# A change to a kernel

A Trainium2 kernel in Tile. Each change is traced through the code before it is run; then its result is given, and at the end why.

## The inputs

From the reference program:

~~~python
D_MODEL = 1024
BATCH = 1
SEQ = 256
DEPTH = 2
GRID_W = 64
CTX_LEN = 256
HEAD_DIM = 64
N_MIXERS = 4
GROUP_W = D_MODEL // N_MIXERS
ROPE_THETA = 10000.0
EPS = 1e-6
NEG_INF = -1e30
SWA_HEADS = GROUP_W // HEAD_DIM
SWA_KV_HEADS = SWA_HEADS // 2
SWA_WINDOW = 128
SWA_BLOCK = 128
GDN_HEADS = GROUP_W // HEAD_DIM
GDN_DK = HEAD_DIM
GDN_DV = HEAD_DIM
GDN_CONV = 5
GDN_CHUNK = 64
MLA_HEADS = GROUP_W // HEAD_DIM
MLA_Q_RANK = D_MODEL // 4
MLA_KV_RANK = D_MODEL // 8
MLA_NOPE = HEAD_DIM
MLA_ROPE = HEAD_DIM // 2
MLA_V = HEAD_DIM
MLA_BLOCK = 128
RET_HEADS = GROUP_W // HEAD_DIM
RET_DK = HEAD_DIM
RET_DV = HEAD_DIM
RET_CHUNK = 64
D_FF = 7 * D_MODEL // 2
N_EXPERTS = 8
TOP_K = 2
D_IN = sum(PROJ_SIZES)
kernel_name = 'hybrid_parallel_head_diffusion_trunk'
~~~

The reference program's inputs, by name, type and shape:

~~~text
x: float32 [1, 256, 1024]
c: float32 [1, 1024]
ctx: float32 [1, 256, 1024]
c_ctx: float32 [1024]
w_mod: float32 [2, 1024, 6144]
b_mod: float32 [2, 6144]
norm1: float32 [2, 1024]
norm2: float32 [2, 1024]
w_in: float32 [2, 1024, 2992]
w_out: float32 [2, 1024, 1024]
swa_sink: float32 [2, 4]
gdn_conv: float32 [2, 5, 768]
gdn_a_log: float32 [2, 2, 4]
gdn_dt_bias: float32 [2, 2, 4]
gdn_norm: float32 [2, 64]
mla_q_norm: float32 [2, 256]
mla_kv_norm: float32 [2, 128]
mla_w_q_up: float32 [2, 256, 384]
mla_w_kv_up: float32 [2, 128, 512]
ret_log_decay: float32 [2, 2, 4]
ret_norm: float32 [2, 256]
ffn_w_gate: float32 [1, 1024, 3584]
ffn_w_up: float32 [1, 1024, 3584]
ffn_w_down: float32 [1, 3584, 1024]
moe_router: float32 [1, 1024, 8]
moe_w_gate: float32 [1, 8, 1024, 3584]
moe_w_up: float32 [1, 8, 1024, 3584]
moe_w_down: float32 [1, 8, 3584, 1024]
final_norm: float32 [1024]
~~~

## The kernel

This version passes the check below. Parts that the changes do not touch are left out, as marked.

~~~python
from contextlib import ExitStack
import numpy as np
import concourse.bacc
import concourse.bass as bass
import concourse.bass_utils
import concourse.tile as tile
from concourse import mybir
from concourse._compat import with_exitstack
F32 = mybir.dt.float32
F32R = mybir.dt.float32r
I32 = mybir.dt.int32
AF = mybir.ActivationFunctionType
OP = mybir.AluOpType
AX = mybir.AxisListType
PSUM = bass.MemoryType.PSUM
D = 1024
KD = 8
# ... lines 18 to 25 left out
ROWN = sum(n for _, n in ROWS)
COLS = (("norm1", 8), ("norm2", 8), ("b_mod", 48), ("mla_q_norm", 2), ("mla_kv_norm", 1), ("gdn_conv", 30))
COLN = sum(n for _, n in COLS)
# ... lines 29 to 32 left out
CSTN = sum(n for _, n in CST)
CST2N = sum(n for _, n in CST2)
def shape_constants():
# ... lines 36 to 52 left out
    for nm, rot in (("h", 64), ("m", 32)):
        nf = rot // 4
        inv = np.float32(10000.0) ** (-np.arange(nf, dtype=np.float32) / np.float32(nf))
# ... lines 56 to 59 left out
        sg = np.repeat(np.array([-1.0, 1.0, -1.0, 1.0]), nf)
# ... lines 61 to 64 left out
    return np.ascontiguousarray(np.concatenate([c[n] for n, _ in CST + CST2], 1).astype(np.float32))
# ... lines 66 to 70 left out
def tile_backbone(ctx: ExitStack, tc: tile.TileContext, x, ctxs, cT, w_mod, w_in, w_out, w_q_up, w_kv_up,
                  fg, fu, fd, router, mg, mu, md, rows, cols, cst, fnorm, out, dbg=None):
# ... lines 73 to 75 left out
    cp = ctx.enter_context(tc.tile_pool(name="cp", bufs=1))
    ct = cp.tile([128, KD, 2], F32, name="ct")
    nc.sync.dma_start(ct, cT)
    cs = cp.tile([128, CSTN], F32, name="cs")
    C = {}
# ... lines 81 to 99 left out
    sp = ctx.enter_context(tc.tile_pool(name="sp", bufs=2))
    hp = ctx.enter_context(tc.tile_pool(name="hp", bufs=1))
    px = ctx.enter_context(ExitStack())
    raw = px.enter_context(tc.tile_pool(name="raw", bufs=5))
    spl = px.enter_context(tc.tile_pool(name="spl", bufs=3))
    up = px.enter_context(tc.tile_pool(name="up", bufs=1))
    pp = px.enter_context(tc.tile_pool(name="pp", bufs=1, space=PSUM))
    lp = px.enter_context(tc.tile_pool(name="lp", bufs=1))
    kp = px.enter_context(tc.tile_pool(name="kp", bufs=1))
    mp = px.enter_context(tc.tile_pool(name="mp", bufs=1))
    class Thread:
        def __init__(self, psum, sbuf):
            self.psum, self.sbuf = psum, sbuf
        def ps(self, name="acc"):
            return pp.tile([128, 512], F32, name=name, tag=self.psum[0], bufs=self.psum[1])
# ... lines 115 to 127 stand in the diff
        return ap.rearrange("p (h d) -> p h d", h=h)
    def rsq(th, src, n):
        y = small(th, n, "rsq_y")
        t = small(th, n, "rsq_t")
        V.tensor_scalar(y.bitcast(I32), src.bitcast(I32), 1, None, op0=OP.logical_shift_right)
        V.tensor_scalar(y.bitcast(I32), y.bitcast(I32), -1, 0x5F3759DF, op0=OP.mult, op1=OP.add)
        for _ in range(3):
            V.tensor_tensor(t, y, y, op=OP.mult)
            V.scalar_tensor_tensor(t, t, -0.5, src, op0=OP.mult, op1=OP.mult)
            V.scalar_tensor_tensor(y, t, 1.5, y, op0=OP.add, op1=OP.mult)
        return y
    def mm3(o_ap, lhs, rhs, start, stop, skip=False):
        lh, ll = lhs
        rh, rl = rhs
# ... lines 142 to 148 stand in the diff
            for c0, c1 in ranges:
                nc.sync.dma_start(r[:, :, w:w + c1 - c0], w2d[r0 + a * 128:r0 + a * 128 + 256, c0:c1].rearrange(
                    "(k p) c -> p k c", p=128))
                w += c1 - c0
            for j in range(2):
                hi = spl.tile([128, 512], F32R, name="hi", tag="hi")
                lo = spl.tile([128, 512], F32R, name="lo", tag="lo")
                with soon():
# ... lines 157 to 164 stand in the diff
                              w2d[a * 128:a * 128 + 512, c0:c0 + 256].rearrange("(k p) c -> p k c", p=128))
            for j in range(2):
                hi = spl.tile([128, 512], F32R, name="hi", tag="hi")
                lo = spl.tile([128, 512], F32R, name="lo", tag="lo")
                with soon():
# ... lines 170 to 187 stand in the diff
            tsplit(hi, lo, src)
            self.t.append((hi, lo))
        def get(self, k, a=slice(0, 256)):
            o = (k % 2) * 256
            return tuple(x[:, o + a.start:o + a.stop] for x in self.t[k // 2])
    def silu2(dst, src, n):
        th = ST.sh("th", n)
        S.activation(th, src, AF.Tanh, scale=0.5)
        V.scalar_tensor_tensor(dst, th, 1.0, src, op0=OP.add, op1=OP.mult)
    dp_ = ctx.enter_context(tc.tile_pool(name="dp", bufs=1, space=bass.MemoryType.DRAM))
    gated = dp_.tile([8, 128], F32, name="gated")
    def dram(t, pat, off=0):
        t = t[:, :]
        return bass.AP(tensor=t.tensor, offset=t.offset + off, ap=[list(p) for p in pat])
    H = {}
    for s in "cx":
        for t in range(2):
            H[s, t] = hp.tile([128, D], F32, name=f"h_{s}{t}")
# ... lines 206 to 208 left out
    sct = cp.tile([128, KD, 32], F32, name="sct")
    V.memset(sct, 0.0)
    th0 = cp.tile([128, KD, 2], F32, name="th0")
    S.activation(th0, ct, AF.Tanh, scale=0.5)
    V.scalar_tensor_tensor(th0, th0, 1.0, ct, op0=OP.add, op1=OP.mult)
    V.tensor_scalar(sct[:, :, 0:2], th0, 0.5, None, op0=OP.mult)
    MOD = [cp.tile([128, 48, 2], F32, name=f"mod{l}") for l in range(2)]
    def mod_part(l, n, a, p, k0, k1):
        r = raw.tile([128, 2, 512], F32, name="raw", tag="raw")
        nc.sync.dma_start(r, w_mod[l, a * 256:(a + 1) * 256, n * 512:(n + 1) * 512].rearrange(
            "(k p) c -> p k c", p=128))
        for j in range(2):
            k = a * 2 + j
            for g in range(4):
                T.matmul(p[32 * g:32 * g + 32, 0:128], sct[:, k, :], r[:, j, g * 128:(g + 1) * 128],
                         start=k == k0, stop=k == k1, skip_group_check=True)
    def mod_out(l, n, row):
        q = ps("modc")
        T.transpose(q[:, 0:128], row, ident)
        V.tensor_tensor(MOD[l][:, 4 * n:4 * n + 4, :], hv(q[:, 0:128])[:, :, 0:2],
# ... lines 229 to 235 stand in the diff
                then()
            row = short("modrow", 128)
            S.copy(row, p[:, 0:128])
# ... lines 239 to 264 stand in the diff
    def gate_rows(scratch, col, factor, p, rr, dst):
        c = small(ST, 8, "gcol")
        V.tensor_scalar(c, col, factor, None, op0=OP.mult)
        T.transpose(p[0:8, 0:128], c, ident)
        V.tensor_copy(rr, p[0:8, 0:128])
        nc.sync.dma_start(scratch[:, :], rr)
        nc.sync.dma_start(dst, dram(scratch, [[0, 128], [1, D]]))
    def gate_tile(l, kind, s, factor, apart=False):
        need_mod(l, 2 * kind + 1)
        g = (mp if apart else lp).tile([128, D], F32, name="gate", tag="kvt" if apart else "gate")
        gate_rows(gated, modcol(l, kind, s), factor, ps("gatep"), short("gate8", 128)[0:8], g)
        return g
    def add_residual(s, t, cc, p, gt):
        with soon():
            tmp = short("rtmp")
            V.tensor_tensor(tmp, p, gt[:, cc], op=OP.mult)
            V.tensor_tensor(H[s, t][:, cc], H[s, t][:, cc], tmp, op=OP.add)
    def norm_rows(s):
        ss = small(ST, 4, "ss")
        for t in range(2):
            for n in range(2):
                junk = NT.sh("junk")
                S.activation(junk, H[s, t][:, n * 512:(n + 1) * 512], AF.Square,
                             accum_out=ss[:, n * 2 + t:n * 2 + t + 1])
        ms = small(ST, 2, "ms")
        V.tensor_tensor(ms, ss[:, 0:2], ss[:, 2:4], op=OP.add)
        V.tensor_scalar(ms, ms, 1.0 / D, EPS, op0=OP.mult, op1=OP.add)
        return rsq(ST, ms, 2)
    def scale_col(l, nm, kind, s):
        scl = small(ST, 8, "scl")
        for a in (slice(0, 4), slice(4, 8)):
# ... lines 296 to 308 stand in the diff
                V.tensor_scalar(hn[:, t * 256:(t + 1) * 256], H[s, t][:, k2 * 256:(k2 + 1) * 256], r[:, t:t + 1], None,
                                op0=OP.mult)
            p = ps("utp")
            for j in range(2):
                for t in range(2):
                    T.transpose(p[:, j * 256 + t * 128:j * 256 + t * 128 + 128],
                                hn[:, t * 256 + j * 128:t * 256 + (j + 1) * 128], ident)
            for j in range(2):
                k = 2 * k2 + j
                V.tensor_scalar(p[:, j * 256:(j + 1) * 256], p[:, j * 256:(j + 1) * 256], scl[:, k:k + 1],
                                sh[:, k:k + 1], op0=OP.mult, op1=OP.add)
            U.add(p)
        return U
    def rope(src, nh, t, kind, th=None):
# ... lines 323 to 326 left out
        th = th or ST
        t1 = hv(th.sh("rope1", n), nh)
        t2 = th.sh("rope2", n)
# ... lines 330 to 337 left out
    def put_mix(s, t, k0):
        if (s, t) not in MIX:
            MIX[s, t] = lp.tile([128, D], F32, name="mix", tag=f"mix{t}")
        return MIX[s, t][:, k0 * 128:k0 * 128 + 256]
    def attend(th, tp, s, t, score_fn, nk, v_fn, scale, sink, k0):
# ... lines 343 to 346 left out
        for h in range(4):
# ... lines 348 to 351 left out
            if sink is not None:
# ... lines 353 to 355 left out
            p = th.sh("p", nk)
            S.activation(p, sc, AF.Exp, bias=nms[:, c], scale=scale, accum_out=den[:, c])
            if sink is not None:
# ... lines 359 to 363 left out
            pt = tp.ps("pt")
            for kt in range(nk // 128):
                T.transpose(pt[:, kt * 128:(kt + 1) * 128], p[:, kt * 128:(kt + 1) * 128], ident)
            pT = tp.sh("pT", nk)
            S.copy(pT, pt[:, :nk])
            po = sc
            for kt in range(nk // 128):
                T.matmul(po[:, 0:64], pT[:, kt * 128:(kt + 1) * 128], v_fn(h, kt), start=kt == 0,
                         stop=kt == nk // 128 - 1)
            V.tensor_scalar(o[:, h * 64:(h + 1) * 64], po[:, 0:64], rd[:, c], None, op0=OP.mult)
    STA = {}
    def swa_in(s, full):
        if s == "c":
            STA["kT"] = kp.tile([128, 512], F32, name="kTa", tag="kTa")
            STA["v"] = kp.tile([128, 4, 128], F32, name="va", tag="va")
        kT, v = STA["kT"], STA["v"]
        off = 0 if s == "c" else 2
        if full:
            STA["qT"] = kp.tile([128, 2, 256], F32, name="qTa", tag="qTa")
        def use(t, src):
            ka = slice((off + t) * 128, (off + t + 1) * 128)
            if not full:
                S.copy(v[:, off + t, :], src[:, 128:256])
                k = short("k", 128)
                S.copy(k, src[:, 0:128])
                p = ps("qkt")
# ... lines 390 to 393 left out
            qk = short("qk", 384)
# ... lines 395 to 403 left out
            p = ps("qkt")
# ... lines 405 to 409 left out
    def swa(th, tp, l, s):
# ... lines 411 to 413 left out
        nk = 512 if s == "x" else 256
        for t in range(2):
            def score(h, t=t):
                g, r = divmod(h, 2)
                p = th.ps("sca")
                rr = slice(g * 64, g * 64 + 64)
                T.matmul(p[:, :nk], qT[rr, r, t * 128:(t + 1) * 128], kT[rr, :nk], start=True, stop=True)
# ... lines 421 to 424 left out
                return p[:, :nk]
            attend(th, tp, s, t, score, nk, lambda h, kt: v[:, kt, (h // 2) * 64:(h // 2) * 64 + 64], 0.125, nsink, 0)
    STC = {}
    def mla_in(l, s, full, c0):
        if s == "c":
            STC["kT"] = kp.tile([96, 4, 512], F32, name="kTm", tag="kTm")
            STC["v"] = kp.tile([128, 4, 256], F32, name="vm", tag="vm")
        kT, vm = STC["kT"], STC["v"]
        if full:
            STC["qT"] = kp.tile([96, 4, 256], F32, name="qTm", tag="qTm")
# ... lines 435 to 442 left out
        def use(t, src):
            if t == 0:
                load()
            n = c0 + 160
            cp_ = ST.sh("pm", n)
            S.copy(cp_, src[:, 0:n])
            return lambda: prep(t, cp_)
        def prep(t, src):
            wkv, wq = W["kv"], W.get("q")
            cq = src[:, 0:256] if full else None
            ckv, kr = src[:, c0:c0 + 128], src[:, c0 + 128:c0 + 160]
            ms = small(AT, 2, "mlams")
            junk = AT.sh("junk", 256)
# ... lines 456 to 463 left out
            cn = AT.sh("cn")
# ... lines 465 to 467 left out
            kk = hv(AT.sh("kk", 384))
# ... lines 469 to 473 left out
            p = AT.ps("cnt")
# ... lines 475 to 478 left out
            cT_ = AT.sh("cT", 384)
# ... lines 480 to 483 left out
            pkv = AT.ps("pkv")
# ... lines 485 to 488 left out
            pk = AT.ps("pk")
# ... lines 490 to 494 left out
            pq = AT.ps("pq")
# ... lines 496 to 498 left out
            qq = hv(AT.sh("qq", 384))
# ... lines 500 to 505 left out
            pq2 = AT.ps("pq2")
# ... lines 507 to 510 left out
    def mla(th, tp, s):
        qT, kT, vm = STC["qT"], STC["kT"], STC["v"]
        nk = 512 if s == "x" else 256
        for t in range(2):
            def score(h, t=t):
                p = th.ps("scm")
                T.matmul(p[:, :nk], qT[:, h, t * 128:(t + 1) * 128], kT[:, h, :nk], start=True, stop=True)
                return p[:, :nk]
            attend(th, tp, s, t, score, nk, lambda h, kt: vm[:, kt, h * 64:(h + 1) * 64], 96.0 ** -0.5, None, 4)
    STD = {}
    def ret_tables(l):
        lg = small(ST, 8, "lg")
        S.activation(lg, R[l]["ret_log_decay"], AF.Exp)
        V.tensor_scalar(lg, lg, -1.0, None, op0=OP.mult)
        d = short("dist", 384)
        G.iota(d, pattern=[[1, 384]], base=-128, channel_multiplier=-1, allow_small_or_imprecise_dtypes=True)
        TL = mp.tile([128, 4, 384], F32, name="TL", tag="TL")
        for h in range(4):
            dp, dm = short("dp", 384), short("dm", 384)
            V.tensor_scalar(dp, d, 0.0, None, op0=OP.max)
            V.tensor_scalar(dm, d, -1.0, 0.0, op0=OP.mult, op1=OP.max)
            S.activation(dp, dp, AF.Exp, scale=lg[:, h:h + 1])
            S.activation(dm, dm, AF.Exp, scale=lg[:, 4 + h:5 + h])
            V.scalar_tensor_tensor(dp, d, 0.0, dp, op0=OP.is_ge, op1=OP.mult)
            V.scalar_tensor_tensor(dm, d, 0.0, dm, op0=OP.is_le, op1=OP.mult)
            V.tensor_tensor(TL[:, h], dp, dm, op=OP.add)
            V.tensor_scalar(TL[:, h], TL[:, h], 0.125, None, op0=OP.mult)
        dk = mp.tile([128, 2, 4, 2], F32, name="dk", tag="dk")
        dq = mp.tile([128, 2, 4, 2], F32, name="dq", tag="dq")
        lgv = lg.rearrange("p (f h) -> p h f", f=2)
        for dst, (b0, m0), (b1, m1) in ((dk, (255, -1), (0, 1)), (dq, (1, 1), (256, -1))):
            ex = small(ST, 4, "ex")
            exv = ex.rearrange("p (t f) -> p t f", t=2)
            for f, (b, m) in enumerate(((b0, m0), (b1, m1))):
                for t in range(2):
                    G.iota(exv[:, t, f:f + 1], pattern=[[0, 1]], base=b + m * 128 * t, channel_multiplier=m,
                           allow_small_or_imprecise_dtypes=True)
            for t in range(2):
                V.tensor_tensor(dst[:, t], lgv, bc(exv[:, t], 1, 4), op=OP.mult)
            S.activation(dst, dst, AF.Exp)
        V.tensor_scalar(dk, dk, 0.125, None, op0=OP.mult)
        STD.update(TL=TL, dk=dk, dq=dq)
    def ret_in(s, full):
        if full:
            STD["kT"] = mp.tile([128, 2, 256], F32, name="kTr", tag="kTr")
            STD["v"] = mp.tile([128, 2, 256], F32, name="vret", tag="vret")
        if s == "c":
            STD["pS"] = AT.ps("retS")
            STD["S"] = mp.tile([128, 2, 128], F32, name="rS", tag="rS")
        def use(t, src):
            k = short("kr", 256)
            if s == "x":
                t1, t2 = rope(hv(src[:, 0:256]), 4, t, "h")
                V.tensor_tensor(hv(k), t1, t2, op=OP.add)
            else:
                S.copy(k, src[:, 0:256])
            if full:
                S.copy(STD["v"][:, t], src[:, 256:512])
                p = ps("krt")
                for j in range(2):
                    T.transpose(p[:, j * 128:(j + 1) * 128], k[:, j * 128:(j + 1) * 128], ident)
                S.copy(STD["kT"][:, :, t * 128:(t + 1) * 128], hv(p[:, 0:256], 2))
            if s == "c":
                dv = short("dv").rearrange("p (h f d) -> p h f d", h=4, f=2)
                for f in range(2):
                    V.tensor_tensor(dv[:, :, f, :], hv(src[:, 256:512]), bc(STD["dk"][:, t, :, f], 2, 64), op=OP.mult)
                for h in range(4):
                    j, b = divmod(h, 2)
                    T.matmul(STD["pS"][b * 64:b * 64 + 64, j * 128:(j + 1) * 128], k[:, h * 64:(h + 1) * 64],
                             dv[:, h].rearrange("p f d -> p (f d)"), start=t == 0 and j == 0, stop=t == 1,
                             skip_group_check=True)
                if t == 1:
                    S.copy(STD["S"], hv(STD["pS"][:, 0:256], 2))
        return use
    def ret_qg(s):
        STD["qT"] = mp.tile([128, 2, 256], F32, name="qTr", tag="qTr")
        STD["g"] = mp.tile([128, 2, 256], F32, name="gr", tag="gr")
        def use(t, src):
            q = short("qr", 256)
# ... lines 590 to 595 left out
            p = ps("qrt")
# ... lines 597 to 600 left out
    def gate_in(dst, src, normrow):
        g = short("g", 256)
        silu2(g, src, 256)
        V.scalar_tensor_tensor(hv(dst), hv(g), 0.5, normrow, op0=OP.mult, op1=OP.mult)
    def ret(th, s):
        qT, kT, v = STD["qT"], STD["kT"], STD["v"]
        po = th.ps("reto")
        for kt in range(2):
            pp = []
            for b in range(2):
                pb = th.ps("retsc")
# ... lines 612 to 615 left out
                w = th.sh("retp")
                V.tensor_tensor(hv(w, 2), hv(pb, 2), STD["TL"][:, b::2, 128 - 128 * kt:384 - 128 * kt], op=OP.mult)
                pp.append(w)
            for t in range(2):
                for h in range(4):
                    j, b = divmod(h, 2)
                    T.matmul(po[:, t * 256 + h * 64:t * 256 + h * 64 + 64],
                             pp[b][:, j * 256 + t * 128:j * 256 + t * 128 + 128], v[:, kt, h * 64:(h + 1) * 64],
                             start=kt == 0 and t == 0 and h == 0, stop=kt == 1, skip_group_check=True)
        oc = th.sh("oc")
        ov = hv(oc, 8)
        src = po
        if s == "x":
            for t in range(2):
                d = th.sh("inter").rearrange("p (b j f d) -> p b j f d", b=2, j=2, f=2)
                for b in range(2):
                    pi = th.ps("retx")
# ... lines 633 to 648 left out
    def gn_out(th, s, oc, g, k0):
        ov = hv(oc, 8)
        sq = th.sh("sq")
# ... lines 652 to 659 left out
    def layer_rows(l):
        STD["rn"] = hv(R[l]["ret_norm"])
        STB["gn"] = bc(R[l]["gdn_norm"], 1, 4)
        ea = mp.tile([128, 16], F32, name="ea", tag="ea")
        for t in range(2):
            S.activation(hv(ea, 2)[:, :, t * 4:t * 4 + 4], hv(R[l]["gdn_a_log"], 2), AF.Exp)
        STB["ea"] = ea
    STB = {}
# ... lines 668 to 675 left out
    DIRS = (("tri_f", "neg_f", "lv_f"), ("tri_r", "neg_r", "lv_r"))
    def conv(l, sq, f, src):
        cv = CL[l]["gdn_conv"][:, f * 5:f * 5 + 5]
        y = short("y", 256)
# ... lines 680 to 685 left out
    def gdn_gate(l, s, full):
        STB["ab"] = mp.tile([128, 2, 16], F32, name="ab", tag="ab")
        if full:
            STB["g"] = mp.tile([128, 2, 256], F32, name="gg", tag="gg")
# ... lines 690 to 698 left out
    def gdn_decay(l):
# ... lines 700 to 719 left out
        g = mp.tile([128, 2, 2, 4], F32, name="gdec", tag="gdec")
# ... lines 721 to 724 left out
        be = mp.tile([128, 16], F32, name="be", tag="be")
        S.activation(be, bb, AF.Exp, scale=-1.0)
        V.tensor_scalar(be, be, 1.0, None, op0=OP.add)
        V.reciprocal(be, be)
        pr = GT[1].ps("grow")
# ... lines 730 to 732 left out
        grow = hv(GT[1].sh("grow", 256)[0:8], 2)
        V.tensor_copy(grow, hv(pr[0:8, 0:256], 2))
        DQ.dma_start(dram(rowd, [[128, 8], [1024, 2], [1, 128]]), grow)
        pc = GT[0].ps("gcum")
# ... lines 737 to 740 left out
        gc = mp.tile([128, 16], F32, name="gc", tag="gc")
        V.tensor_copy(gc, pc[:, 0:16])
        el = mp.tile([128, 16], F32, name="el", tag="el")
        V.tensor_tensor(el, pc[:, 16:32], gc, op=OP.subtract)
        S.activation(el, el, AF.Exp)
        eg = mp.tile([128, 16], F32, name="eg", tag="eg")
        S.activation(eg, gc, AF.Exp)
        neg = mp.tile([128, 16], F32, name="neg", tag="neg")
# ... lines 749 to 751 left out
        et2 = mp.tile([128, 2, 2, 2], F32, name="et2", tag="et2")
# ... lines 753 to 758 left out
        for t in range(2):
            for d in range(2):
                ET = mp.tile([128, 512], F32, name="ET", tag=f"ET{d}", bufs=2)
# ... lines 762 to 769 left out
    def gdn(l, s, full):
        sq = STB["sq"]
        kv = mp.tile([128, 2, 512], F32, name="kvt", tag="kvt")
        ss = small(GT[0], 16, "gss")
        for t in range(2):
            jk = GT[t].sh("jk")
            pk = GT[t].ps("kvp")
# ... lines 777 to 781 left out
            if full:
                pq = GT[t].ps("qp")
# ... lines 784 to 794 left out
        if full:
            rq = mp.tile([128, 8], F32, name="rq", tag="rq")
            V.tensor_scalar(rq, rr[:, 0:8], 0.125, None, op0=OP.mult)
        bp = mp.tile([128, 2, 2, 4], F32, name="bp", tag="bp")
        rk2 = small(GT[0], 8, "rk2")
        V.tensor_tensor(rk2, rk, rk, op=OP.mult)
        V.tensor_tensor(bp, STB["be"].rearrange("p (t d h) -> p t d h", t=2, d=2), bc(hv(rk2, 2), 2, 2), op=OP.mult)
        bpe = mp.tile([128, 2, 2, 4], F32, name="bpe", tag="bpe")
# ... lines 803 to 808 left out
        for t in range(2):
            ts_ = slice(t * 128, t * 128 + 128)
            for d in range(2):
                sysA[t, d] = hv(mp.tile([128, 512], F32, name="A", tag=f"A{d}", bufs=2))
            for b in range(2):
                gq = GT[t].ps("gq")
                rows_ = slice(b * 64, b * 64 + 64)
                for j in range(2):
                    T.matmul(gq[:, j * 256:j * 256 + 128], sq[rows_, 2 + j, ts_], sq[rows_, 2 + j, ts_], start=True,
                             stop=True)
                    if full:
                        T.matmul(gq[:, j * 256 + 128:j * 256 + 256], sq[rows_, 2 + j, ts_], sq[rows_, j, ts_],
                                 start=True, stop=True)
                for d in range(2):
                    ET = att[t, d]
                    for j in range(2):
                        h = 2 * j + b
                        V.scalar_tensor_tensor(sysA[t, d][:, h], ET[:, h], bp[:, t, d, h:h + 1],
                                               gq[:, j * 256:j * 256 + 128], op0=OP.mult, op1=OP.mult)
                    if full:
                        V.tensor_tensor(ET[:, b::2, :], ET[:, b::2, :], hv(gq, 2)[:, :, 128:256], op=OP.mult)
            for d in range(2):
                DQ.dma_start(mats(sysd, d * 2 + t), sysA[t, d])
        def gh(d, n):
            return mp.tile([128, 256], F32, name=n, tag=f"gh{d}", bufs=3)
# ... lines 834 to 852 left out
        def inverse(t, d, rs_):
            A, lv, q = sysA[t, d], C[DIRS[d][2]], d * 2 + t
            DT = rs_.big("DT")
            DD = rs_.big("DD")
            DT, DD = hv(DT), hv(DD)
            DQ.dma_start(DD, mats(invd, q))
            DQ.dma_start(DT, mats(invt, q))
            for li, sz in enumerate(LV):
                o_ = 0 if d == 0 else sz
                dv = DD.rearrange("p h (n w) -> p h n w", w=2 * sz)[:, :, :, o_:o_ + sz]
                p1 = rs_.ps("inv1")
                for h in range(4):
                    T.matmul(p1[:, h * 64:(h + 1) * 64], A[:, h], dv[:, h], start=True, stop=True)
                t1 = hv(rs_.half("t1"))
                V.tensor_tensor(t1, hv(p1[:, 0:256]), bc(lv[:, li * 64:(li + 1) * 64], 1, 4), op=OP.mult)
                p2 = rs_.ps("inv2")
                for h in range(4):
                    T.matmul(p2[:, h * 64:(h + 1) * 64], DT[:, h], t1[:, h], start=True, stop=True)
                V.tensor_tensor(dv, dv, p2[:, 0:256].rearrange("p (h n w) -> p h n w", h=4, w=sz), op=OP.subtract)
                pt = rs_.ps("dtr")
                for h in range(4):
                    T.transpose(pt[:, h * 128:(h + 1) * 128], DD[:, h], ident)
                S.copy(DT.rearrange("p h c -> p (h c)"), pt)
            r0, r1 = (slice(0, 64), slice(64, 128))[::1 if d == 0 else -1]
            p1 = rs_.ps("top1")
            for h in range(4):
                T.matmul(p1[r1, h * 64:(h + 1) * 64], A[r0, h, r1], DD[r0, h, r0], start=True, stop=True,
# ... lines 880 to 882 left out
            p2 = rs_.ps("top2")
            for h in range(4):
                T.matmul(p2[r0, h * 64:(h + 1) * 64], t1[r1, h], DT[r1, h, r1], start=True, stop=True,
                         skip_group_check=True)
            S.copy(DT[r0, :, r1], hv(p2[r0, 0:256]))
            return DT
        oacc = mp.tile([128, 2, 256], F32, name="oacc", tag="oacc") if full else None
        touched = set()
        def scan(step, d, DT, at, rs_):
            t = step if d == 0 else 1 - step
            ts_ = slice(t * 128, t * 128 + 128)
            st = STB.get(("s", d)) if not (s == "c" and step == 0) else None
            if st is not None:
                rv = hv(rs_.half("rv"))
                qs = hv(rs_.half("qs")) if full else None
                kq = rs_.ps("kq")
                for j in range(2):
                    T.matmul(kq[:, j * 128:j * 128 + 128], sq[:, 2 + j, ts_], st[:, j], start=True, stop=True)
                    if full:
                        T.matmul(kq[:, 256 + j * 128:384 + j * 128], sq[:, j, ts_], st[:, j], start=True, stop=True)
# ... lines 903 to 909 left out
            py = rs_.ps("py")
            for h in range(4):
                T.matmul(py[:, h * 64:(h + 1) * 64], DT[:, h], rv[:, h], start=True, stop=True)
# ... lines 913 to 918 left out
            if not (s == "x" and step == 1):
                pd = rs_.ps("pd")
# ... lines 921 to 926 left out
                for b in range(2):
                    q = slice(b * 64, b * 64 + 64)
                    if st is None:
                        V.tensor_copy(ns[q, :, q], hv(pd[q, 0:128], 2))
                        continue
                    for j in range(2):
                        V.scalar_tensor_tensor(ns[q, j, q], st[q, j, q], et2[q, t, d, j:j + 1],
                                               pd[q, j * 64:(j + 1) * 64], op0=OP.mult, op1=OP.add)
                STB["s", d] = ns
            if full:
                po = rs_.ps("go")
                for h in range(4):
                    T.matmul(po[:, h * 64:(h + 1) * 64], at[:, h], vk[:, h], start=True, stop=True)
                oa = hv(oacc[:, t])
                if st is not None:
# ... lines 942 to 949 left out
        class Res:
            pass
        def res(d):
            r_ = Res()
            r_.ps = GT[d].ps
            r_.big = lambda n: mp.tile([128, 512], F32, name=n, tag=f"{n}{d}")
            r_.half = lambda n: gh(d, n)
            return r_
        for step in range(2):
            for d in range(2):
                t = step if d == 0 else 1 - step
                rs_ = res(d)
                DT = inverse(t, d, rs_)
                scan(step, d, DT, att[t, d], rs_)
        if full:
            of = oacc.rearrange("p t c -> p (t c)")
            V.tensor_tensor(hv(of, 8), hv(of, 8), bc(rq, 2, 64), op=OP.mult)
# ... lines 967 to 982 stand in the diff
                if nxt:
                    later.append(nxt)
            for f in later:
                f()
            later.clear()
# ... lines 988 to 999 stand in the diff
        def gdn_groups():
            tok([(1280, 1552)], gdn_gate(l, s, True))
            feat(2, 4)
            feat(0, 2)
            yield
        def ret_groups():
            tok([(2224, 2736)], ret_in(s, True))
            tok([(1968, 2224), (2736, 2992)], ret_qg(s))
            yield
        def att_groups():
            tok([(1552, 1968)], mla_in(l, s, True, 256))
            yield
            tok([(0, 512)], swa_in(s, True))
            yield
# ... lines 1014 to 1021 stand in the diff
        def groups():
            for g in order:
# ... lines 1024 to 1030 stand in the diff
            for j in range(2):
                for t in range(2):
                    T.transpose(p[:, j * 256 + t * 128:j * 256 + t * 128 + 128],
                                MIX[s, t][:, (2 * k2 + j) * 128:(2 * k2 + j + 1) * 128], ident)
# ... lines 1035 to 1045 stand in the diff
        with soon():
# ... lines 1047 to 1080 stand in the diff
    def tapT(name, s):
        if name in dbg:
            for t in range(2):
                nc.sync.dma_start(dbg[name][t * 128:(t + 1) * 128], H[s, t])
    def tapM(name, s):
        if name in dbg:
            for t in range(2):
                nc.sync.dma_start(dbg[name][t * 128:(t + 1) * 128], MIX[s, t])
    def first_loads():
        nc.sync.dma_start(cs, cst[:, 0:CSTN])
        nc.sync.dma_start(cl, cols)
        load_stream("c")
        STN["c"] = norm_rows("c")
    nc.sync.dma_start(rw, bass.AP(tensor=rows.tensor, offset=rows.offset, ap=[[0, 128], [ROWN, 2], [1, ROWN]]))
    layer_rows(0)
    ret_tables(0)
    mod(0, [0, 2, 1, 3], first_loads)
    zero = short("zero")
    V.memset(zero, 0.0)
    for t in (invd, invt):
        for w in range(4):
            nc.sync.dma_start(t[:, w * 512:(w + 1) * 512], zero)
        nc.sync.dma_start(t[:, 2048:2064], zero[:, 0:16])
    STATE = [[mp.tile([128, 2, 128], F32, name=f"st{d}{i}", tag=f"st{d}{i}") for i in range(2)] for d in range(2)]
# ... lines 1105 to 1113 stand in the diff
    ret(AT, "c")
    mla(AT, AT, "c")
    swa(AT, AT, 0, "c")
    tapM("m_c0", "c")
    load_stream("x")
    g = proj(0, "x", "rga")
    for _ in range(3):
        next(g)
    outproj(0, "c")
    for _ in g:
        pass
    gdn(0, "x", True)
    ret(AT, "x")
    mla(AT, AT, "x")
# ... lines 1128 to 1149 stand in the diff
    g = proj(1, "x", "gra")
    next(g)
    with soon():
        gdn(1, "x", True)
    next(g)
    ret(AT, "x")
# ... lines 1156 to 1164 stand in the diff
    px.close()
    ep = ctx.enter_context(tc.tile_pool(name="ep", bufs=1, reuse_waits="tile"))
    er = ctx.enter_context(tc.tile_pool(name="er", bufs=8, side="right", reuse_waits="tile"))
    er2 = ctx.enter_context(tc.tile_pool(name="er2", bufs=2, side="right", reuse_waits="tile"))
    es_ = ctx.enter_context(tc.tile_pool(name="es", bufs=7, reuse_waits="tile"))
    ew = ctx.enter_context(tc.tile_pool(name="ew", bufs=6, reuse_waits="tile"))
    eg = ctx.enter_context(tc.tile_pool(name="eg", bufs=2, reuse_waits="tile"))
    pgu = ctx.enter_context(tc.tile_pool(name="pgu", bufs=4, space=PSUM, reuse_waits="tile"))
    pdn = ctx.enter_context(tc.tile_pool(name="pdn", bufs=2, space=PSUM, reuse_waits="tile"))
    ptr = ctx.enter_context(tc.tile_pool(name="ptr", bufs=2, space=PSUM, reuse_waits="tile"))
    def pt_(name):
        return ptr.tile([128, 512], F32, name=name, tag="tr")
    def pg_(name):
        return pgu.tile([128, 512], F32, name=name, tag="gu")
    def sh_(name):
        return ew.tile([128, 512], F32, name=name, tag="w")
    def norm_rows2():
        ss = small(ST, 4, "ss")
# ... lines 1183 to 1186 left out
        ms = small(ST, 2, "ms")
        V.tensor_tensor(ms, ss[:, 0:2], ss[:, 2:4], op=OP.add)
        V.tensor_scalar(ms, ms, 1.0 / D, EPS, op0=OP.mult, op1=OP.add)
        return rsq(ST, ms, 2)
# ... lines 1191 to 1197 left out
    hn = [ep.tile([128, D], F32, name=f"hn{t}", tag=f"hn{t}") for t in range(2)]
# ... lines 1199 to 1203 left out
    rt = ep.tile([128, KD, NE], F32, name="rt", tag="rt")
    nc.sync.dma_start(rt, router.rearrange("(k p) e -> p k e", p=128))
    plg = pg_("plg")
    for k2 in range(4):
# ... lines 1208 to 1217 left out
        for j in range(2):
            k = 2 * k2 + j
            for t in range(2):
                T.matmul(plg[:, t * 8:t * 8 + 8], u[:, j * 256 + t * 128:j * 256 + t * 128 + 128], rt[:, k, :],
                         start=k == 0 and t == 0, stop=k == KD - 1, skip_group_check=True)
# ... lines 1223 to 1272 left out
    fa = [ep.tile([128, D], F32, name=f"fa{t}", tag=f"fa{t}") for t in range(2)]
    nslab = [0]
    def wsl(w2d, r0, c0):
# ... lines 1276 to 1279 left out
        q.dma_start(rr_, w2d[r0:r0 + 512, c0:c0 + 512].rearrange("(k p) c -> p k c", p=128))
# ... lines 1281 to 1286 left out
    def gather(e, rnd):
        oh = sh_("oh")
        for t in range(2):
            o_ = oh[:, t * 128:(t + 1) * 128]
            if rnd:
                rk_ = small(ST, 1, "rk_")
# ... lines 1293 to 1296 left out
        hi = eg.tile([128, KD, 128], F32R, name="xhi", tag="xhi")
        lo = eg.tile([128, KD, 128], F32R, name="xlo", tag="xlo")
# ... lines 1299 to 1318 left out
    def part(xs, w, e, f):
        hi, lo = xs[:2]
        p = pg_("gu")
        for a in range(2):
            for j, wh, wl in wsl(w[e], a * 512, f * 512):
                k = a * 4 + j
                mm3(p, (hi[:, k], lo[:, k]), (wh, wl), k == 0, k == KD - 1)
        return p
    def hidden(pg, pu):
        th = sh_("eth")
        with soon():
            S.activation(th, pg, AF.Tanh, scale=0.5)
            V.scalar_tensor_tensor(th, th, 1.0, pg, op0=OP.add, op1=OP.mult)
            V.tensor_tensor(th, th, pu, op=OP.mult)
        return th
    def turn(th):
        with soon():
# ... lines 1336 to 1343 left out
    def down(pdo, h2, e, f):
        hh, hl = h2
        for n in range(2):
            for j, wh, wl in wsl(md[e], f * 512, n * 512):
                mm3(pdo[n], (hh[:, j], hl[:, j]), (wh, wl), f == 0 and j == 0, f == NF - 1 and j == 3)
    def scatter(pdo, ohT, e, first):
        y = eg.tile([128, D], F32, name="y", tag="y")
# ... lines 1351 to 1361 left out
    def experts(rnd):
        prev, nxt, acc = None, gather(0, rnd), None
        for e in range(NE):
            xs = nxt
            for f in range(NF):
                pg = part(xs, mg, e, f)
                h2 = turn(prev[0]) if prev else None
                pu = part(xs, mu, e, f)
                th = hidden(pg, pu)
                if f == NF - 2 and e + 1 < NE:
                    nxt = gather(e + 1, rnd)
                if prev:
                    acc = finish(prev, h2, acc, rnd)
                prev = (th, e, f, xs[2])
        finish(prev, turn(prev[0]), acc, rnd)
    def finish(prev, h2, acc, rnd):
        _, e, f, ohT = prev
        if f == 0:
            acc = [pdn.tile([128, 512], F32, name="pd", tag="pd") for _ in range(2)]
        down(acc, h2, e, f)
        if f == NF - 1:
            scatter(acc, ohT, e, rnd == 0 and e == 0)
        return acc
    gt = ep.tile([128, D], F32, name="g2t", tag="g2t")
    gate_rows(gated, modcol(1, 5, "x"), 1.0, pt_("gatep"), sh_("gate8")[0:8, 0:128], gt)
# ... lines 1387 to 1390 left out
    for t in range(2):
        V.tensor_tensor(fa[t], fa[t], gt, op=OP.mult)
        V.tensor_tensor(H["x", t], H["x", t], fa[t], op=OP.add)
    fn = eg.tile([128, D], F32, name="fn", tag="y")
    nc.sync.dma_start(fn, bass.AP(tensor=fnorm.tensor, offset=fnorm.offset, ap=[[0, 128], [1, D]]))
# ... lines 1396 to 1399 left out
def layout(**inp):
# ... lines 1401 to 1409 left out
    for k, n in (("fg", "ffn_w_gate"), ("fu", "ffn_w_up"), ("fd", "ffn_w_down"), ("router", "moe_router"),
# ... lines 1411 to 1423 left out
def kernel(**inputs):
# ... lines 1425 to 1428 left out
    o = nc.dram_tensor("out_0_dram", (256, D), F32, kind="ExternalOutput").ap()
# ... lines 1430 to 1433 left out
    return np.asarray(r.results[0]["out_0_dram"]).reshape(1, 256, D)
~~~

## The check

Each version is built for the chip and then run in the instruction-level simulator with its race detector on. The run must end, and the outputs must be finite and agree with the reference within bounds. A version can fail by a data race, a semaphore race, a deadlock, NaN or inf, wrong values, a read of memory that it has not written, or a refusal by the build. The simulator fills memory that was never written with NaN and refuses most reads of bytes that still belong to an earlier tile. Tile gives a tile its slot at its first write; tiles of one tag take their slots in the order in which the code first writes them, while other ready work may be reordered; a deadlock over slots is found when the kernel is built.

## Change 1, to the kernel above

~~~diff
--- before.py
+++ after.py
@@ -115,13 +115,24 @@
         def sh(self, name, n=512, dtype=F32):
             pool = mp if self in GT else lp
             return pool.tile([128, 512], dtype, name=name, tag=self.sbuf[0], bufs=self.sbuf[1])[:, :n]
-    ST = Thread(("acc", 4), ("sw", 7))
+    class Long(Thread):
+        run, alone = 0, True
+        def acc(self, n=2):
+            return [pp.tile([128, 512], F32, name="acc", tag=f"a{self.run}", bufs=2) for _ in range(n)]
+        def done(self):
+            self.run ^= 1
+        def ps(self, name):
+            b = 1 - self.run
+            if self.alone:
+                self.done()
+            return pp.tile([128, 512], F32, name=name, tag=f"a{b}", bufs=2)
+    ST = Long(None, ("sw", 7))
     AT = Thread(("am", 2), ("aw", 4))
-    NT = Thread(("acc", 4), ("nw", 2))
+    NT = Thread(None, ("nw", 2))
     GT = [Thread((f"g{d}", 1), (f"gw{d}", 1)) for d in range(2)]
     def small(th, n, name):
         return sp.tile([128, n], F32, name=name, tag=f"{th.sbuf[0]}s{n}", bufs=6 if n == 32 else 10 if n < 16 else 14)
-    short, ps, pa = ST.sh, ST.ps, ST.ps
+    short, ps = ST.sh, ST.ps
     def soon():
         return tc.high_priority(offset=6000)
     def hv(ap, h=4):
@@ -142,7 +153,7 @@
         T.matmul(o_ap, lh, rh, start=start, stop=False, skip_group_check=skip)
         T.matmul(o_ap, lh, rl, start=False, stop=False, skip_group_check=skip)
         T.matmul(o_ap, ll, rh, start=False, stop=stop, skip_group_check=skip)
-    def slabs(w2d, nk, ranges, r0=0):
+    def slabs(w2d, nk, ranges, r0=0, ticks=()):
         for a in range(0, nk, 2):
             r = raw.tile([128, 2, 512], F32, name="raw", tag="raw")
             w = 0
@@ -157,8 +168,9 @@
                     S.copy(hi[:, :w], r[:, j, :w])
                     V.tensor_tensor(lo[:, :w], r[:, j, :w], hi[:, :w].bitcast(F32), op=OP.subtract)
                 yield a + j, hi[:, :w], lo[:, :w]
-            tick()
-    def halfslabs(w2d, nk, c0):
+            if a // 2 in ticks:
+                tick()
+    def halfslabs(w2d, nk, c0, ticks=()):
         for a in range(0, nk, 4):
             r = raw.tile([128, 2, 512], F32, name="raw", tag="raw")
             nc.sync.dma_start(r.rearrange("p a (b c) -> p (a b) c", c=256),
@@ -170,18 +182,20 @@
                     tsplit(hi, lo, r[:, j])
                 for i in range(2):
                     yield a + j * 2 + i, hi[:, i * 256:i * 256 + 256], lo[:, i * 256:i * 256 + 256]
-            tick()
+            if a // 4 in ticks:
+                tick()
     def tsplit(dst_hi, dst_lo, src):
         S.copy(dst_hi, src)
         V.tensor_tensor(dst_lo, src, dst_hi.bitcast(F32), op=OP.subtract)
     class Parts:
-        def __init__(self, apart=False):
-            self.t, self.apart = [], apart
+        def __init__(self, tags=None):
+            self.t, self.tags = [], tags
         def tile(self, n):
             i = len(self.t)
-            if self.apart:
-                return mp.tile([128, 512], F32R, name=f"u{n}", tag=f"A{i % 2}" if n == "h" else f"D{'DT'[i // 2]}{i % 2}",
-                               bufs=2 if n == "h" else 1)
+            if self.tags:
+                tag = self.tags[2 * i + (n == "l")]
+                return (kp if tag == "qTa" else mp).tile([128, 512], F32R, name=f"u{n}", tag=tag,
+                                                         bufs=2 if tag in ("A0", "A1") else 1)
             return up.tile([128, 512], F32R, name=f"u{n}", tag=f"u{n}{i}")
         def add(self, src):
             hi, lo = self.tile("h"), self.tile("l")
@@ -229,7 +243,7 @@
                         bc(CL[l]["b_mod"][:, 4 * n:4 * n + 4], 2, 2), op=OP.add)
     def mod(l, chunks, then):
         for n in chunks:
-            p = pa("modp")
+            p = ps("modp")
             for a in range(4):
                 mod_part(l, n, a, p, 0, KD - 1)
             if n == chunks[0]:
@@ -239,26 +253,28 @@
             mod_out(l, n, row)
     mrow = cp.tile([128, 128], F32, name="mrow")
     def mod_step(l, n, a):
-        p = pa("modp")
+        p = ps("modp")
         mod_part(l, n, a, p, 2 * a, 2 * a + 1)
         if a == 0:
             V.tensor_copy(mrow, p[:, 0:128])
         else:
             V.tensor_tensor(mrow, mrow, p[:, 0:128], op=OP.add)
-        if a == 3:
-            mod_out(l, n, mrow)
     class Fill:
-        steps, every, n = [], 1, 0
-    def put_fill(l, chunks, every):
+        steps, out = [], None
+    def put_fill(l, chunks):
         Fill.steps += [(l, n, a) for n in chunks for a in range(4)]
-        Fill.every, Fill.n = every, 0
     def tick():
-        Fill.n += 1
-        if Fill.steps and Fill.n % Fill.every == 0:
-            mod_step(*Fill.steps.pop(0))
+        if Fill.out:
+            mod_out(*Fill.out, mrow)
+            Fill.out = None
+        if Fill.steps:
+            l, n, a = Fill.steps.pop(0)
+            mod_step(l, n, a)
+            if a == 3:
+                Fill.out = l, n
     def need_mod(l, n):
-        while any(st[0] == l and st[1] <= n for st in Fill.steps):
-            mod_step(*Fill.steps.pop(0))
+        while Fill.out or any(st[0] == l and st[1] <= n for st in Fill.steps):
+            tick()
     SI = {"x": 0, "c": 1}
     def modcol(l, kind, s):
         return MOD[l][:, kind * 8:kind * 8 + 8, SI[s]]
@@ -296,13 +312,13 @@
             V.scalar_tensor_tensor(scl[:, a], modcol(l, kind, s)[:, a], 1.0, CL[l][nm][:, a], op0=OP.add, op1=OP.mult)
         return scl
     STN = {}
-    def ut(l, which, s):
+    def ut(l, which, s, tags=None):
         nm, ksh, ksc = (("norm1", 0, 1), ("norm2", 3, 4))[which]
         need_mod(l, 2 * ksc + 1)
         r = STN.pop(s) if s in STN else norm_rows(s)
         scl = scale_col(l, nm, ksc, s)
         sh = modcol(l, ksh, s)
-        U = Parts()
+        U = Parts(tags)
         for k2 in range(4):
             hn = NT.sh("hn")
             for t in range(2):
@@ -967,16 +983,18 @@
             gn_out(GT[0], s, of, STB["g"], 2)
     def proj(l, s, order):
         with soon():
-            U = ut(l, 0, s)
+            U = ut(l, 0, s, None if order else ("oacc", "gg", "qTr", "gr", "kTr", "vret", "qTa", "qTa"))
         w = w_in[l]
         later = []
+        ticks = range(4) if l == 0 else ()
         def tok(ranges, use):
             width = sum(b - a for a, b in ranges)
-            p2 = [pa() for _ in range(2)]
-            for k, wh, wl in slabs(w, KD, ranges):
+            p2 = ST.acc()
+            for k, wh, wl in slabs(w, KD, ranges, ticks=ticks):
                 for t in range(2):
                     a = slice(t * 128, t * 128 + 128)
                     mm3(p2[t][:, :width], U.get(k, a), (wh, wl), k == 0, k == KD - 1)
+            ST.done()
             for t in range(2):
                 with soon():
                     nxt = use(t, p2[t])
@@ -988,12 +1006,13 @@
         def feat(f0, nf):
             if f0 == 2:
                 STB["sq"] = mp.tile([128, 6, 256], F32, name="sqkv", tag="sqkv")
-            b = [pa() for _ in range((nf + 1) // 2)]
-            for k, wh, wl in slabs(w, KD, [(512 + f0 * 128, 512 + (f0 + nf) * 128)]):
+            b = ST.acc((nf + 1) // 2)
+            for k, wh, wl in slabs(w, KD, [(512 + f0 * 128, 512 + (f0 + nf) * 128)], ticks=ticks):
                 for f in range(nf):
                     a = slice(f * 128, f * 128 + 128)
                     mm3(b[f // 2][:, (f % 2) * 256:(f % 2) * 256 + 256], (wh[:, a], wl[:, a]),
                         U.get(k), k == 0 and f % 2 == 0, k == KD - 1, skip=True)
+            ST.done()
             for f in range(nf):
                 with soon():
                     conv(l, STB["sq"], f0 + f, b[f // 2][:, (f % 2) * 256:(f % 2) * 256 + 256])
@@ -1014,8 +1033,8 @@
         def short_groups():
             tok([(1536, 1552)], gdn_gate(l, s, False))
             feat(2, 4)
+            tok([(2224, 2736)], ret_in(s, False))
             yield
-            tok([(2224, 2736)], ret_in(s, False))
             tok([(1808, 1968)], mla_in(l, s, False, 0))
             tok([(256, 512)], swa_in(s, False))
             yield
@@ -1024,7 +1043,7 @@
                 yield from {"g": gdn_groups, "r": ret_groups, "a": att_groups}[g]()
         return groups() if order else short_groups()
     def outproj(l, s, gt=None):
-        U = Parts(gt is None)
+        U = Parts(("A0", "A0", "A1", "A1", "DT0", "DT1", "DD0", "DD1") if gt is None else None)
         gt = gt or gate_tile(l, 2, s, 1.0, True)
         for k2 in range(4):
             p = ps("mixt")
@@ -1035,11 +1054,12 @@
             U.add(p)
         del MIX[s, 0], MIX[s, 1]
         for n in range(2):
-            p2 = [pa() for _ in range(2)]
+            p2 = ST.acc()
             for k, wh, wl in slabs(w_out[l], KD, [(n * 512, n * 512 + 512)]):
                 for t in range(2):
                     a = slice(t * 128, t * 128 + 128)
                     mm3(p2[t], U.get(k, a), (wh, wl), k == 0, k == KD - 1)
+            ST.done()
             for t in range(2):
                 add_residual(s, t, slice(n * 512, n * 512 + 512), p2[t], gt)
     def ffn(l, s):
@@ -1047,34 +1067,38 @@
             gt = gate_tile(l, 5, s, 0.5)
             U = ut(l, 1, s)
         for gq in range(FF // 512):
-            pg = [pa() for _ in range(2)]
-            for k, wh, wl in slabs(fg, KD, [(gq * 512, gq * 512 + 512)]):
+            pg = ST.acc()
+            for k, wh, wl in slabs(fg, KD, [(gq * 512, gq * 512 + 512)], ticks=(1,)):
                 for f in range(4):
                     a = slice(f * 128, f * 128 + 128)
                     mm3(pg[f // 2][:, (f % 2) * 256:(f % 2) * 256 + 256], (wh[:, a], wl[:, a]),
                         U.get(k), k == 0 and f % 2 == 0, k == KD - 1, skip=True)
+            ST.done()
             hh, hl = [], []
             for i in range(2):
                 with soon():
                     t1 = short("fs")
                     silu2(t1, pg[i], 512)
-                pu = pa()
-                for k, wh, wl in halfslabs(fu, KD, gq * 512 + i * 256):
+                pu, = ST.acc(1)
+                for k, wh, wl in halfslabs(fu, KD, gq * 512 + i * 256, ticks=(0,)):
                     for f in range(2):
                         a = slice(f * 128, f * 128 + 128)
                         mm3(pu[:, f * 256:f * 256 + 256], (wh[:, a], wl[:, a]), U.get(k), k == 0 and f == 0,
                             k == KD - 1, skip=True)
+                if i:
+                    ST.done()
                 with soon():
                     V.tensor_tensor(t1, t1, pu, op=OP.mult)
                     hh.append(ST.sh("hh", 512, F32R))
                     hl.append(ST.sh("hl", 512, F32R))
                     tsplit(hh[i], hl[i], t1)
             for n in range(2):
-                p2 = [pa() for _ in range(2)]
-                for k, wh, wl in slabs(fd, 4, [(n * 512, n * 512 + 512)], r0=gq * 512):
+                p2 = ST.acc()
+                for k, wh, wl in slabs(fd, 4, [(n * 512, n * 512 + 512)], r0=gq * 512, ticks=(0,) * n):
                     for t in range(2):
                         a = slice((k % 2) * 256 + t * 128, (k % 2) * 256 + t * 128 + 128)
                         mm3(p2[t], (hh[k // 2][:, a], hl[k // 2][:, a]), (wh, wl), k == 0, k == 3)
+                ST.done()
                 for t in range(2):
                     add_residual(s, t, slice(n * 512, n * 512 + 512), p2[t], gt)
             yield
@@ -1105,9 +1129,10 @@
     for d in range(2):
         for i in range(2):
             V.memset(STATE[d][i], 0.0)
+    ST.alone = False
     g = proj(0, "c", "gra")
     next(g)
-    put_fill(0, range(4, 12), 1)
+    put_fill(0, range(4, 12))
     for _ in g:
         pass
     gdn(0, "c", True)
@@ -1128,22 +1153,26 @@
     swa(AT, AT, 0, "x")
     tapM("m_x0", "x")
     need_mod(0, 11)
-    put_fill(1, range(12), 3)
+    put_fill(1, range(12))
     g = ffn(0, "c")
     for _ in range(5):
         next(g)
     outproj(0, "x")
+    layer_rows(1)
+    ret_tables(1)
     for _ in g:
         pass
     tapT("h_c0", "c")
-    with soon():
-        layer_rows(1)
-        ret_tables(1)
-    for _ in ffn(0, "x"):
+    g = ffn(0, "x")
+    for _ in range(2):
+        next(g)
+    c1 = proj(1, "c", "")
+    next(c1)
+    gdn(1, "c", False)
+    for _ in g:
         pass
-    for _ in proj(1, "c", ""):
+    for _ in c1:
         pass
-    gdn(1, "c", False)
     tapT("h_x0", "x")
     if "stop0" in dbg:
         return
@@ -1156,9 +1185,11 @@
     gt = gate_tile(1, 2, "x", 1.0)
     for _ in g:
         pass
+    ST.alone = True
     swa(ST, AT, 1, "x")
     mla(ST, AT, "x")
     tapM("m_x1", "x")
+    ST.alone = False
     outproj(1, "x", gt)
     tapT("h_x1", "x")
     need_mod(1, 11)
~~~

### Trace

1. The hunks, in order:
 - `Long(Thread)` replaces the "acc" ring of 4 PSUM slots with tags `a0` and `a1`, 2 slots each. `ST` becomes `Long`, `NT` loses its PSUM tag, and `pa` goes.
 - `slabs` and `halfslabs` take `ticks`, and tick only in the listed trips.
 - `Parts` takes a tuple of tags instead of `apart`, picking `kp` for `qTa` and `mp` otherwise.
 - `mod` and `mod_step` use `ps`; `Fill`, `tick` and `need_mod` change so that in `tick` `mod_out` is put off to the next tick.
 - `ut` passes tags to `Parts`.
 - `proj`, `tok` and `feat` use `ST.acc()` and `ST.done()`, and an empty `order` gives U eight named tags.
 - `short_groups` moves `ret_in` ahead of its first yield.
 - `outproj` names its eight tags.
 - `ffn` uses acc/done with ticks.
 - The driver sets `alone`, moves `layer_rows(1)` and `ret_tables(1)`, and runs `proj(1,"c","")` and `gdn(1,"c",False)` inside `ffn(0,"x")`.

2. PSUM total. Before: acc 4, am 2, g0 1, g1 1, which is 8 banks. After: a0 2, a1 2, am 2, g0 1, g1 1, again 8. Each tile is [128,512] fp32, 2 KiB, one bank, so the printed pools fit the 8 banks.

3. Can a tick inside an open accumulation wait on its own group? In `ffn`, with run=0, `pg = ST.acc()` takes both a0 slots. The tick at a//2 = 1 calls `ps`, where `b = 1 - self.run` = 1, so it uses a1 and the open pair is untouched. After `done`, run=1. `pu, = ST.acc(1)` takes a1, and the tick in `halfslabs` uses a0, whose slot holds `pg[0]`. Its last read, `silu2(t1, pg[i], 512)` for i=0, is already written ahead of that tick. At i=1 `silu2` of `pg[1]` precedes the tick as well. `if i: ST.done()` sets run=0, so p2 takes a0 for n=0 and a1 for n=1. No cycle appears.

4. Does the delayed `mod_out` read `mrow` after the next step overwrites it? In `tick`, `mod_out(*Fill.out, mrow)` comes before `mod_step`. At a=3, `Fill.out = l, n` is set, the next tick transposes `mrow` first, and only then does a=0 copy over it. `need_mod` also loops while `Fill.out` is set, so the last chunk is flushed. The value order holds.

5. `alone` phase. With `alone` True each `ps` flips run, so allocations alternate a1, a0, a1, a0, giving four slots in all. `ST.alone = False` precedes `proj(0,"c","gra")`, the first printed user of `acc`.

6. `Parts` with tags, in `outproj`. `self.tags[2 * i + (n == "l")]` gives pair 0 A0/A0, pair 1 A1/A1, pair 2 DT0/DT1, pair 3 DD0/DD1. The two A0 tiles are both live, and `bufs=2 if tag in ("A0", "A1") else 1` gives that tag two slots. The other four tags appear once each. This closes.

7. `Parts` with tags, in `proj(1,"c","")`. The tuple is `("oacc", "gg", "qTr", "gr", "kTr", "vret", "qTa", "qTa")`. `ut` runs `for k2 in range(4)` and calls `U.add(p)` once each, so i runs 0 to 3:
 - i=0: hi oacc, lo gg.
 - i=1: hi qTr, lo gr.
 - i=2: hi kTr, lo vret.
 - i=3: index 6 gives hi qTa, index 7 gives lo qTa.
 The first six are six distinct one-slot tags. The last pair shares one tag.

8. How many slots has `qTa`? The call is `kp.tile([128, 512], F32R, ..., tag=tag, bufs=2 if tag in ("A0", "A1") else 1)`, so bufs=1, and `kp` is opened with `bufs=1`. The other user, `STA["qT"] = kp.tile([128, 2, 256], ...)`, names no bufs and has 512 fp32 per partition, 2 KiB. One slot therefore holds one [128,512] tile and never two.

9. Following the fourth pair: `add` does `hi, lo = self.tile("h"), self.tile("l")`, then `tsplit(hi, lo, src)`. `S.copy(dst_hi, src)` first-writes hi and takes the qTa slot, once layer 0's qT has been released. Next, `V.tensor_tensor(dst_lo, src, dst_hi.bitcast(F32), ...)` is lo's first write, so it needs a qTa slot. That slot is freed only when every accessor of hi is done. One accessor of hi is this very instruction, which reads `dst_hi`; others are the later `mm3` matmuls with `U.get(k)` for k=6 and 7, which also need lo. The instruction waits for a release that depends on itself.

10. Could something else give the slot? Reordering does not help, since the read of hi by lo's writer is a data dependence. Could the branch not run? `None if order else (...)` with order "" takes the tuple, and `c1 = proj(1, "c", "")` with `next(c1)` is reached unless an early return fires; the printed return at `"stop0" in dbg` comes after it. So the cycle is met on every schedule.

11. Remaining places, briefly. The other tags held by U (oacc, gg, qTr, gr, kTr, vret) are not first-written in `gdn(1,"c",False)` or the `full=False` inputs, because their printed allocations stand under `full` or in `ret_qg`. `ret_in(s, False)` with s "c" now runs earlier; it reads `STD["dk"]`, which `ret_tables(1)` writes before `ffn(0,"x")`, after `ret(AT,"x")` of layer 0 is done with `TL`. `ret_in` takes `STD["pS"]` from am and finishes with it at t=1. No second fault stands out.

12. Weighing. The PSUM rotation, ticks and moved tables close on printed lines. The pair sharing `qTa` with one slot is a certain cycle of slot waits, found when the kernel is built, before any value is computed. The forecast is a deadlock over slots.

Verdict before the run: it deadlocks (chance of passing: 4 in 100).

### Result

The version deadlocked.

~~~text
DeadlockException: Deadlock detected!
Tile ul_9796 (needed by I-9798, InstTensorTensor from kernel.py::189) is waiting for a slot of tag 'qTa' of pool 'kp' (bufs=1); all of that tag's slots are held by uh_9795.
Tile hi_9999 (needed by I-10001, InstTensorCopy from kernel.py::168) is waiting for a slot of tag 'hi' (without tag= or offset=, a tile's tag is its name) of pool 'spl' (bufs=3); all of that tag's slots are held by hi_9870, hi_9880, hi_9983.
Tile acc_9980 (needed by I-9993, InstMatmult from kernel.py::153) is waiting for a slot of tag 'a1' of pool 'pp' (bufs=2); all of that tag's slots are held by acc_9979, utp_9788.
Tile raw_10179 (needed by I-10180, InstDMACopy from kernel.py::161) is waiting for a slot of tag 'raw' (without tag= or offset=, a tile's tag is its name) of pool 'raw' (bufs=5); all of that tag's slots are held by raw_10015, raw_10049, raw_10083, raw_10157, raw_9981.
If the tiles on a line above must be live at the same time, raise bufs= for their tag or give some of them another tag.
  line 1461, in kernel: with tile.TileContext(nc) as tc:
~~~

## Trying a fix

Steps 8 and 9 found it: `ul_9796` waits for `qTa` of `kp` (bufs=1), held by `uh_9795`; the `hi`, `a1` and `raw` lines follow. The last low half needs another free slot; `mix0` in `lp` is idle between `outproj(0, "x")` and layer 1's x mixers.

~~~diff
--- before.py
+++ after.py
@@ -195,5 +195,5 @@
             if self.tags:
                 tag = self.tags[2 * i + (n == "l")]
-                return (kp if tag == "qTa" else mp).tile([128, 512], F32R, name=f"u{n}", tag=tag,
+                return {"qTa": kp, "mix0": lp}.get(tag, mp).tile([128, 512], F32R, name=f"u{n}", tag=tag,
                                                          bufs=2 if tag in ("A0", "A1") else 1)
             return up.tile([128, 512], F32R, name=f"u{n}", tag=f"u{n}{i}")
@@ -984,5 +984,5 @@
     def proj(l, s, order):
         with soon():
-            U = ut(l, 0, s, None if order else ("oacc", "gg", "qTr", "gr", "kTr", "vret", "qTa", "qTa"))
+            U = ut(l, 0, s, None if order else ("oacc", "gg", "qTr", "gr", "kTr", "vret", "qTa", "mix0"))
         w = w_in[l]
         later = []
~~~

All eight halves now have slots of their own. The `mix0` slot already holds [128, D] fp32, 4 KiB, so a 2 KiB half adds no space. Its layer 0 tile is last used in `outproj(0, "x")`, and its next use is a layer 1 x mixer, after `c1` ends. The risk left is a second fault that the deadlock hid, in the `a0` and `a1` rotation or in the interleaved layer 1 work, partly on left-out lines. Chance of passing: 84 in 100.

The patched version passed the check.

The run confirms that the cycle is gone and that no second fault stops this version; it was not run on a chip. The patch cures the fault for the check and keeps the interleaving. It gives up a little freedom: the first layer 1 write to `mix0` must wait for the low half's last use. That `mix0` is idle rests partly on left-out lines. Two slots for `qTa`, with `bufs=2` at both of its allocations, might be another cure, untested, for 2 KiB more per partition.

## Why change 1 failed

The rule comes from the code and the message: two tiles that are live together need two slots, and an instruction that reads one tile while first writing another keeps both live.

Before the change, `ut` called `Parts()` and each half had its own tag, `tag=f"u{n}{i}"` in `up`. The listed tags took that protection away for `proj(1, "c", "")`.

On a chip. The build stops while the instructions are being ordered, so no program exists and nothing reaches a chip.

The trace in hindsight. The forecast of a deadlock was right. Steps 7 to 9 decided it: the tag pair, the one-slot count, and the instruction that both writes lo and reads hi. Step 3's "No cycle appears" concerned the ticks in `ffn`; the `a1` line of the message does not contradict it, since `utp_9788` is likely held by the stuck split. Recounted: 2+2+2+1+1 is 8 banks, and `[128, 2, 256]` in fp32 is 2 KiB per partition. The patched version passes with the lines of steps 2 to 6 and 11 as they were, apart from the pool choice in `Parts.tile`, so within this check no second fault stood behind the first. Step 11's word on `gdn(1,"c",False)` rested partly on left-out lines.

To carry over. When a change puts the hi and lo tiles of a split under listed tags, count, for each tag, the listed tiles that are live together against its `bufs`. Lo's first write reads hi, so a one-slot tag listed for both halves of one split can never give lo its slot.
